# A change to a kernel

A Trainium2 kernel in Tile. Each change is traced through the code before it is run; then its result is given, and at the end why.

## The inputs

From the reference program:

~~~python
D_MODEL = 1024
BATCH = 1
SEQ = 2048
DEPTH = 1
D_MIX = 2 * D_MODEL
D_ATT = D_MIX // 2
ATT_HEAD_DIM = 64
ATT_HEADS = D_ATT // ATT_HEAD_DIM
ATT_STEPS = 128
DILATIONS = (1, 4, 16)
D_SSM = D_MIX - D_ATT
SSM_HEAD_DIM = 64
SSM_HEADS = D_SSM // SSM_HEAD_DIM
SSM_GROUPS = 2
SSM_STATE = 128
CONV_WIDTH = 4
CHUNK = 128
D_CONV = D_SSM + 2 * SSM_GROUPS * SSM_STATE
D_IN_PROJ = 4 * D_ATT + D_SSM + D_CONV + SSM_HEADS
SPLITS = (D_ATT, 2 * D_ATT, 3 * D_ATT, 4 * D_ATT, 4 * D_ATT + D_SSM, 4 * D_ATT + D_SSM + D_CONV)
NORM_EPS = 1e-5
kernel_name = 'hybrid_dilated_attn_ssd_block'
_drawn_inputs = setup_inputs
def setup_inputs(seed: int = 0) -> dict:
    key = jax.random.key(seed)
    ks = jax.random.split(key, 14)
    beta = (8.0 * DEPTH) ** -0.25
    f32 = jnp.float32
    x = jax.random.normal(ks[0], (BATCH, SEQ, D_MODEL), f32)
    col_scale = np.ones((D_IN_PROJ,), np.float32)
    col_scale[2 * D_ATT:3 * D_ATT] = beta
    col_scale[4 * D_ATT + D_SSM:4 * D_ATT + 2 * D_SSM] = beta
    w_in = jax.random.normal(ks[1], (DEPTH, D_MODEL, D_IN_PROJ), f32) * (D_MODEL ** -0.5) * jnp.asarray(col_scale)
    conv_w = jax.random.normal(ks[2], (DEPTH, CONV_WIDTH, D_CONV), f32) * (CONV_WIDTH ** -0.5)
    conv_b = 0.02 * jax.random.normal(ks[3], (DEPTH, D_CONV), f32)
    dt0 = jnp.exp(jax.random.uniform(ks[4], (DEPTH, SSM_HEADS), f32, math.log(1e-3), math.log(1e-1)))
    dt_bias = dt0 + jnp.log(-jnp.expm1(-dt0))
    a_log = jnp.log(jax.random.uniform(ks[5], (DEPTH, SSM_HEADS), f32, 1.0, 16.0))
    d_skip = 1.0 + 0.1 * jax.random.normal(ks[6], (DEPTH, SSM_HEADS), f32)
    att_norm_g = 1.0 + 0.1 * jax.random.normal(ks[7], (DEPTH, D_ATT), f32)
    ssm_norm_g = 1.0 + 0.1 * jax.random.normal(ks[8], (DEPTH, D_SSM), f32)
    w_out = jax.random.normal(ks[9], (DEPTH, D_MIX, D_MODEL), f32) * (D_MIX ** -0.5) * beta
    ln_g = 1.0 + 0.1 * jax.random.normal(ks[10], (DEPTH, D_MODEL), f32)
    ln_b = 0.02 * jax.random.normal(ks[11], (DEPTH, D_MODEL), f32)
    return {'x': x, 'w_in': w_in, 'conv_w': conv_w, 'conv_b': conv_b, 'dt_bias': dt_bias,
            'a_log': a_log, 'd_skip': d_skip, 'att_norm_g': att_norm_g, 'ssm_norm_g': ssm_norm_g,
            'w_out': w_out, 'ln_g': ln_g, 'ln_b': ln_b}
def setup_inputs(seed=0):
    import zlib
    import numpy as np
    out = dict(_drawn_inputs(seed))
    spreads = {}
    factors = {'conv_b': 3.806, 'ln_b': 2.849, 'd_skip': 2.683}
    for name, (base, spread) in spreads.items():
        noise = np.random.default_rng([zlib.crc32(name.encode()), seed]).standard_normal(out[name].shape)
        drawn = base * np.exp(spread * noise) if base else spread * noise
        out[name] = __import__('jax').numpy.asarray(drawn.astype(out[name].dtype))
    for name, factor in factors.items():
        out[name] = (out[name] * factor).astype(out[name].dtype)
    return out
~~~

## The kernel

This version passes the check below. Parts that the changes do not touch are left out, as marked.

~~~python
from contextlib import ExitStack
import numpy as np
import concourse.bass as bass
import concourse.tile as tile
from concourse import mybir
from concourse._compat import with_exitstack
F32 = mybir.dt.float32
F32R = mybir.dt.float32r
AF = mybir.ActivationFunctionType
OP = mybir.AluOpType
PSUM = bass.MemoryType.PSUM
DRAM = bass.MemoryType.DRAM
S = 2048
D = 1024
NR = 16
NJ = 128
BIG = 1.0e30
EPS = 1e-5
RR = [4 * (r % 4) + r // 4 for r in range(NR)]
# ... lines 20 to 22 left out
def hybrid_layer(ctx, tc, xb, xc, w52, wv, wdt, convw, convb, dtb, alog, dskp, gcol, wout,
                 lng, lnb, tabs, cst, out):
    nc = tc.nc
    def dap(t, off, ap):
        return bass.AP(tensor=t.tensor, offset=t.offset + off, ap=ap)
# ... lines 28 to 32 left out
    d_q = [dtile(f"d_q{i}", [128, S]) for i in range(8)]
    d_k = [dtile(f"d_k{i}", [128, S]) for i in range(8)]
    d_za = [dtile(f"d_za{i}", [128, S]) for i in range(8)]
# ... lines 36 to 46 left out
    d_ua = dtile("d_ua", [16, 128, 7, 128])
    d_st = [dtile(f"d_st{i}", [3, 4, S]) for i in range(8)]
    d_wd = [dtile(f"d_wd{i}", [3, 2, S]) for i in range(8)]
# ... lines 50 to 56 left out
    with ExitStack() as c1:
# ... lines 58 to 61 left out
        def home(nm, x, dt=F32R):
            return tp.tile([128, 4, 512], dt, name=f"T{nm}{x}")
        wp = c1.enter_context(tc.tile_pool(name="wp", bufs=1, reuse_waits="tile"))
# ... lines 65 to 70 left out
        def flush():
            while later.get(count[0]):
                later[count[0]].pop(0)()
            count[0] += 1
        class Tokens:
# ... lines 76 to 86 left out
            def load(self, nm, queue, ks=(0, 1, 2, 3), n=4):
                src = xb[self.p, self.BLOCK[nm]]
                few = nm == "R12" and not self.wide
# ... lines 90 to 93 left out
                elif ks[0] == 0:
                    self.r[nm] = home(*self.place[nm], F32)
                for k in ks[::n]:
                    t = self.r["X"][k] if few else self.r[nm][:, k:k + n].rearrange("p k t -> p (k t)")
                    queue.dma_start(t, src[:, 512 * k:512 * (k + n)])
            def at(self, nm, s):
                return self.r["X"][s.start] if nm == "X" else self.r[nm][:, s]
            def minus(self, o, a, b, ks, place=None):
                if place and ks[0] == 0:
                    self.r[o] = home(*place, F32)
                for s in self.cut(ks, (o, a, b)):
                    x, y, z = [self.at(n, s) if n == "X" else self.at(n, s) for n in (o, a, b)]
# ... lines 106 to 108 left out
            def split(self, nm, src, ks):
                if ks[0] == 0:
                    T[nm] = [home(nm, x) for x in "hl"]
                for s in self.cut(ks, (src,)):
                    h, l, r = T[nm][0][:, s], T[nm][1][:, s], self.at(src, s)
                    if src == "X":
                        h, l = h[:, 0], l[:, 0]
                    nc.scalar.copy(h, r)
# ... lines 117 to 126 left out
            def step(self, n, ks=(0, 1, 2, 3)):
                f, *a = self.steps[n]
                place = a.pop() if isinstance(a[-1], tuple) else None
# ... lines 130 to 133 left out
        def column_load(q, ct0, ct1, queue, part=False):
            def load(nm, ct, h):
                q[nm] = wp.tile([128, 4, 128], F32, name="wr", bufs=7)
                queue.dma_start(q[nm], w52[ct][:, 4 * h:4 * h + 4, :])
            def first():
                if not part:
# ... lines 140 to 142 left out
            return steps if part else steps + [lambda: load("A21", ct1, 0)]
        def wide_load(q, s, pool):
            def load(nm, queue, ks=(0, 1, 2, 3)):
                ci, kh = int(nm[1]) - 1, int(nm[2]) - 1
                if ks[0] == 0:
                    q[nm] = pool.tile([128, 4, 256], F32, name=nm) if nm != "A12" else wp.tile([128, 4, 256], F32, name="w4")
                a, b = ks[0], ks[-1] + 1
                queue.dma_start(q[nm][:, a:b].rearrange("p k c -> p (k c)"), wv[s, ci, kh][:, 256 * a:256 * b])
# ... lines 151 to 168 left out
        def column_side(W, q, save, low=nc.gpsimd):
            tt = lambda o, a, b, op=OP.subtract: nc.vector.tensor_tensor(q[o], q[a], q[b], op=op)
            def two(i, nm, ks=(0, 1, 2, 3)):
                s = slice(ks[0], ks[-1] + 1)
                h, l, r = W[i][:, 0, s], W[i][:, 1, s], q[nm][:, s]
                nc.scalar.copy(h, r)
# ... lines 175 to 177 left out
            def sums():
                tt("S1", "A21", "A22", OP.add)
# ... lines 180 to 186 left out
        def column_reload(W, u, q):
            def step(i):
# ... lines 189 to 191 left out
                else:
                    nm = {0: "A11", 2: "A12", 5: "A22"}[i]
                    nc.scalar.copy(t[:, 0], q[nm])
                    nc.gpsimd.tensor_tensor(t[:, 1], q[nm], t[:, 0].bitcast(F32), op=OP.subtract)
# ... lines 196 to 200 left out
        def keep(ps):
            e = ev.tile([128, 512], F32, name="ev")
            nc.scalar.copy(e, ps)
            return e
        def products(W, fin, to=None):
            def mm(ps, i, start=True):
# ... lines 207 to 214 left out
            def put(ci, q, a, e, op=OP.add):
                if to:
                    v = lambda x: x.rearrange("p (s j) -> p s j", j=NJ)
# ... lines 218 to 222 left out
            mm(pa, 0)
            p1 = keep(pa)
            flush()
            mm(pc, 1)
            p5 = keep(pc)
            flush()
            mm(pb, 2)
            put(0, 0, pb, p1)
            flush()
            mm(pa, 3, False)
            u2 = keep(pa)
            flush()
            mm(pc, 4, False)
            put(0, 1, pc, u2)
            flush()
            mm(pd, 5)
            p4 = keep(pd)
            flush()
            mm(pa, 6, False)
# ... lines 242 to 244 left out
        def wide_products(W, fin, ramp=False, more=lambda nm: None):
            def mm(ps, i, start=True):
# ... lines 247 to 250 left out
                for r, k in order:
                    o, t = ps[r // 2][:, 256 * (r % 2):256 * (r % 2) + 256], slice(r * NJ, r * NJ + NJ)
# ... lines 253 to 257 left out
            def put(ci, q, a, e, op=OP.add):
# ... lines 259 to 264 left out
            def first():
                p5.extend(both(mm(pc, 1)))
                more("T1")
                flush()
            def second():
                put(0, 0, mm([ss.tile([128, 512], F32, name="ss") for _ in range(2)], 2), p1)
# ... lines 271 to 273 left out
            p1 = both(mm(pa, 0))
# ... lines 275 to 278 left out
            mm(pa, 3, False)
# ... lines 280 to 282 left out
            mm(pc, 4, False)
# ... lines 284 to 286 left out
            mm(pd, 5)
            p4 = both(pd)
            flush()
            mm(pa, 6, False)
# ... lines 291 to 293 left out
        def fin_v(s, p):
            def f(ci, q, b, e):
                for x in range(2):
                    nc.sync.dma_start(dap(d_v[0], 4 * (8 * p + 4 * q + 2 * b + x) * D + 512 * s + 256 * ci,
                                          [[64 * D, 32], [D, 4], [1, 256]]), e[:, 256 * x:256 * x + 256])
            return f
        def steps_of(p, pool, wd):
            banks = {0: pp.tile([128, 512], F32, name="pp")}
            e = pool.tile([128, 512], F32, name="de")
            def sums(nm):
                c, a, x = {"B11": (0, 0, 0), "T1": (1, 0, None), "B21": (0, 1, 1), "B22": (1, 1, 2)}[nm]
# ... lines 305 to 307 left out
                for k in range(4):
                    for j, w in ((0, 32), (1, 16)):
                        nc.tensor.matmul(ps[0:w, :], wd[:, k + 4 * a, 0:w], T[nm][j][:, k],
                                         start=(a == k == j == 0), stop=(k == 3 and j == 1), skip_group_check=True)
                if x is not None:
                    nc.scalar.copy(e[32 * x:32 * x + 32], ps[0:32])
            def turn():
                ps = ss.tile([128, 512], F32, name="ss")
                for r in range(4):
                    nc.tensor.transpose(ps[:, 96 * r:96 * r + 96], e[0:96, r * NJ:r * NJ + NJ], ident[0:96, 0:96])
                y = pool.tile([128, 3, 4, 32], F32, name="dt4")
                nc.scalar.copy(y, ps[:, 0:384].rearrange("p (r x c) -> p x r c", x=3, r=4))
                add = lambda o, a, b: nc.vector.tensor_tensor(o, a, b, op=OP.add)
                z = y[:, :, :, 0:16]
                add(z, z, y[:, :, :, 16:32])
                add(z[:, 2], z[:, 2], z[:, 0])
                nc.sync.dma_start(d_dt[:, 8 * p:8 * p + 8].rearrange("p (x r) c -> p x r c", x=2), z[:, 1:3])
            return sums, turn
        def split_w(e, hf, raw, t):
            g = gc[:, e:e + 1]
            nc.scalar.activation(t[:, 0], raw, AF.Copy, scale=g)
            nc.vector.scalar_tensor_tensor(t[:, 1], raw, g, t[:, 0].bitcast(F32), op0=OP.mult, op1=OP.subtract)
# ... lines 330 to 335 left out
        def fin_z(p, i):
            def f(ci, q, e):
                nc.scalar.activation(e, e, AF.Silu)
                s = 512 * (2 * p + q)
                nc.sync.dma_start(d_za[i + ci][:, s:s + 512], e)
# ... lines 341 to 346 left out
        def fin_zs(p, i):
            t = cp.tile([128, 16, 2, 8, 8], F32, name="ez", bufs=1)
            def f(ci, q, e):
                nc.scalar.activation(t[:, :, ci, 4 * q:4 * q + 4].rearrange("p n r j -> p r n j"),
                                     e.rearrange("p (r n j) -> p r n j", r=4, j=8), AF.Silu)
                if (ci, q) == (1, 0):
                    nc.sync.dma_start(dap(d_zs[i // 4], 256 * p + i % 4 * 64,
# ... lines 354 to 360 left out
        def conv_tile(i, U):
            u = cp.tile([128, 19, NJ], F32, name="U", bufs=2)
            for tb in range(2):
                nc.gpsimd.dma_start(u[:, 3 + tb:19:4, :], d_cu[i][:, tb].rearrange("p (s j) -> p s j", j=NJ))
            nc.gpsimd.dma_start(u[:, 0, 1:NJ], d_cu[i][:, 1, 3 * NJ:4 * NJ - 1])
            nc.gpsimd.memset(u[:, 0:3, 0:1], 0.0)
            U.append(u)
        def conv_fin(i, U):
            def f(ci, q, e):
                nc.vector.tensor_copy(U[ci][:, 1 + q, 1:NJ], U[ci][:, 17 + q, 0:NJ - 1])
# ... lines 371 to 374 left out
        def conv_steps(U, i):
# ... lines 376 to 380 left out
            def tap(c, j):
                nc.vector.scalar_tensor_tensor(acc[c], U[:, 4 * c + j:4 * c + j + 4, :].rearrange("p s j -> p (s j)"),
                                               cw[:, i, j:j + 1], acc[c], op0=OP.mult, op1=OP.add)
            def last(c):
                if c == 0:
                    out.append(cp.tile([128, 16, NR, 8], F32, name="co", bufs=1))
# ... lines 387 to 393 left out
                if i < 8:
                    t = d_xs[i // 4]
                    nc.sync.dma_start(dap(t, (i % 4) * 128, [[512, 128], [128 * 512, 16], [1, 128]]), o2)
                else:
                    t = d_bc[i % 2]
                    nc.sync.dma_start(dap(t, ((i - 8) // 2) * 128, [[4096, 128], [256, 16], [1, 128]]), o2)
            steps = []
            for c in range(4):
# ... lines 402 to 405 left out
                steps.append((2 + (3 * c + 2) // 2, lambda c=c: last(c)))
            return steps
        def decays(dp):
# ... lines 409 to 415 left out
            bb = lambda a: a[:, None, :].to_broadcast([128, 16, 16])
            v3 = lambda a: a.rearrange("p (n h) -> p n h", h=16)
            xr = dp.tile([128, 16, 16], F32, name="xr")
            for r in range(NR):
                nc.sync.dma_start(xr[8 * r:8 * r + 8], dap(d_dt, r * 16, [[256, 8], [2048, 16], [1, 16]]))
            yield
            nc.vector.tensor_tensor(xr, xr, bb(dtbt), op=OP.add)
# ... lines 423 to 426 left out
            nc.vector.tensor_scalar(z, u, 2.0, None, op0=OP.add)
            nc.vector.reciprocal(z, z)
            nc.vector.tensor_tensor(z, z, u, op=OP.mult)
            yield
            z2 = dp.tile([128, 16, 16], F32, name="z2")
            nc.vector.tensor_tensor(z2, z, z, op=OP.mult)
            h = dp.tile([128, 16, 16], F32, name="h")
            nc.vector.tensor_scalar(h, z2, 2.0 / 17, 2.0 / 15, op0=OP.mult, op1=OP.add)
            for m in (13, 11, 9, 7, 5, 3, 1):
                nc.vector.tensor_tensor(h, h, z2, op=OP.mult)
                nc.vector.tensor_scalar(h, h, 2.0 / m, None, op0=OP.add)
                if m in (11, 7, 3):
                    yield
            nc.vector.tensor_tensor(h, h, z, op=OP.mult)
            nc.vector.tensor_scalar(xr, xr, 0.0, None, op0=OP.max)
            nc.vector.tensor_tensor(dts, xr, h, op=OP.add)
            yield
            nc.scalar.activation(al, al, AF.Exp)
            nc.vector.tensor_scalar(al, al, -1.0, None, op0=OP.mult)
            adt = dp.tile([128, 16, 16], F32, name="adt")
            nc.vector.tensor_tensor(adt, dts, bb(al), op=OP.mult)
# ... lines 448 to 464 left out
            nc.sync.dma_start(dap(d_cs, 0, [[128, 128], [128 * 128, 2], [1, 128]]), cst2)
        def copy_v(s, b):
            o = (b % 4 * 512 + b // 4 * 16) * D + 512 * s
            nc.gpsimd.dma_start(dap(d_v[1], b * 128 * D + 512 * s, [[16 * D, 8], [D, 16], [1, 512]]),
                                dap(d_v[0], o, [[64 * D, 8], [D, 16], [1, 512]]))
        b64 = lambda a, n, g: a[:, n, 8 * g:8 * g + 8][:, :, None].to_broadcast([128, 8, 64])
# ... lines 471 to 479 left out
        def ssd_decay(A):
            n, g = A["n"], A["g"]
            A["csb"] = csb = sd.tile([128, 8, 128], F32, name="csb", bufs=1)
            nc.scalar.dma_start(csb, dap(d_cs, (n * 16 + g * 8) * 128, [[0, 128], [128, 8], [1, 128]]))
        def ssd1(A):
# ... lines 485 to 489 left out
            nc.vector.tensor_tensor(h64(xdt), h64(px), b64(dts, n, g), op=OP.mult)
# ... lines 491 to 493 left out
            if n < 15:
                A["bs"] = bs = [sd.tile([128, 128], F32R, name=f"bs{p}", bufs=b) for p, b in (("h", 2), ("l", 1))]
                nc.scalar.copy(bs[0], pb[:, 0:128])
                A["xde"] = xde = sd.tile([128, 512], F32, name="xde")
                nc.gpsimd.tensor_tensor(h64(xde), h64(xdt), b64(een, n, g), op=OP.mult)
# ... lines 499 to 502 left out
        def ssd2(A):
            n, g, csb, mt, pb = [A[k] for k in ("n", "g", "csb", "mt", "pb")]
            nc.scalar.activation(mt, mt, AF.Exp, scale=-1.0)
            nc.vector.tensor_tensor(pb[:, 256:384], pb[:, 128:256], tri, op=OP.mult)
            if n < 15:
                nc.vector.tensor_tensor(A["bs"][1], pb[:, 0:128], A["bs"][0].bitcast(F32), op=OP.subtract)
            nc.vector.tensor_tensor(mt, mt, pb[:, 256:384][:, None, :].to_broadcast([128, 8, 128]), op=OP.mult)
            if n < 15:
                A["xds"] = xds = [sd.tile([128, 512], F32R, name=f"xde{p}") for p in "hl"]
                nc.scalar.copy(xds[0], A["xde"])
# ... lines 513 to 518 left out
        def ssd3(A):
            g = A["g"]
            A["xd"] = xd = sd.tile([128, 4, 128], F32, name="xd")
            A["zt"] = zt = sd.tile([128, 2, 4, 64], F32, name="zt", bufs=1)
            nc.scalar.dma_start(zt, d_zs[g][A["n"]])
        def ssd4(A):
            n, g, xdt, mt, xd = [A[k] for k in ("n", "g", "xdt", "mt", "xd")]
            if n:
# ... lines 527 to 531 left out
                nc.vector.tensor_tensor(y, v4(po), y, op=OP.mult)
                if n < 15:
                    nc.gpsimd.tensor_tensor(h64(H[g]), h64(H[g]), b64(dec, n, g), op=OP.mult)
# ... lines 535 to 539 left out
            for c in range(4):
                nc.vector.scalar_tensor_tensor(xd[:, c], A["xs"][:, c], dsk[:, 4 * g + c:4 * g + c + 1],
                                               pd[:, 128 * c:128 * c + 128], op0=OP.mult, op1=OP.add)
            if n:
                nc.gpsimd.tensor_tensor(xd, xd, y, op=OP.add)
        def ssd5(A):
            n, g, xd, zt = [A[k] for k in ("n", "g", "xd", "zt")]
            if n < 15:
# ... lines 548 to 551 left out
                if n:
                    nc.vector.tensor_tensor(H[g], H[g], pst, op=OP.add)
# ... lines 554 to 556 left out
            nc.vector.tensor_tensor(yz, yz, zt.rearrange("p h c l -> p c h l"), op=OP.mult)
# ... lines 558 to 572 left out
        def ssd_plan():
            nonlocal sd, H
            cps.close()
            sd = c1.enter_context(tc.tile_pool(name="sd", bufs=1, side="right", reuse_waits="tile"))
# ... lines 577 to 579 left out
            for i, at in enumerate(spots):
                n0 = at - count[0]
# ... lines 582 to 592 left out
        def ask(m, n, queue):
# ... lines 594 to 596 left out
            if kind == "v":
                if n == 1 and ph == 1 and i == 1:
                    f = wide_load(Q.setdefault(m + 1, {}), i, vr)
                    for t, nm in ((0, "A11"), (0, "A21"), (1, "A22"), (1, "A12")):
                        after(t, lambda nm=nm: f(nm, queue))
# ... lines 602 to 606 left out
            for t, f in zip(times, column_load(Q.setdefault(m + n, {}), ct, ct + 1, queue, ph == 2)):
# ... lines 608 to 628 left out
        E = mybir.EngineType
        cps, sub = ExitStack(), ExitStack()
        cp = cps.enter_context(tc.tile_pool(name="cpa", bufs=1, side="right", reuse_waits="tile"))
        with tc.manual_schedule(engines={E.PE, E.DVE, E.Activation, E.Pool}):
# ... lines 633 to 659 left out
            nc.scalar.copy(wdr[:, :, 0:16], wdraw)
# ... lines 661 to 688 left out
            for m, (ph, (kind, i)) in enumerate(jobs):
                p = ph % 2
                if m + 1 < len(jobs):
                    prepare(m)
                    if jobs[m + 1][0] != ph:
                        tok = Tokens(jobs[m + 1][0] % 2)
                        for t, nm in ((0, "R12"), (1, "R11"), (3, "R22"), (5, "R21")):
                            after(t, lambda nm=nm, k=tok: k.load(nm, nc.gpsimd))
# ... lines 697 to 701 left out
                if kind == "v":
# ... lines 703 to 710 left out
                    more = lambda nm, m=m, dt=dt: [dt[0](n) for n in MORE.get(m, {}).get(nm, ())]
# ... lines 712 to 748 left out
    with ExitStack() as c2:
        qk = [c2.enter_context(tc.tile_pool(name=f"qk{i}", bufs=1, side="right", reuse_waits="tile")) for i in range(2)]
        stp = c2.enter_context(tc.tile_pool(name="stp", bufs=2, side="right", reuse_waits="tile"))
        cm_ = c2.enter_context(tc.tile_pool(name="cm", bufs=1, side="right", reuse_waits="tile"))
        psN = c2.enter_context(tc.tile_pool(name="psN", bufs=1, space=PSUM, reuse_waits="tile"))
        io = c2.enter_context(tc.tile_pool(name="io", bufs=1, reuse_waits="tile"))
        psS = c2.enter_context(tc.tile_pool(name="psS", bufs=4, space=PSUM, reuse_waits="tile"))
        psT = c2.enter_context(tc.tile_pool(name="psT", bufs=2, space=PSUM, reuse_waits="tile"))
        f2 = lambda a: a.rearrange("p r j -> p (r j)")
        f4 = lambda a: a.rearrange("p a b j -> p (a b j)")
        def load_pair(pr):
            A = {"pr": pr, "num": [], "tab": {}, "v": {}, "vs": {}}
            A["st"] = stp.tile([128, 192], F32, name="st")
            return A
        def load_x(A, x):
            t = qk[A["pr"] % 2].tile([128, NR, NJ], F32, name=x)
            nc.gpsimd.dma_start(f2(t), (d_q if x == "q" else d_k)[A["pr"]])
            A[x] = {0: t} if x == "q" else t
        def load_tab(A, d, queue=nc.sync):
            pr = A["pr"]
            tb = A["tab"][d] = io.tile([128, 2, (128, 320, 320)[d]], F32, name=f"tb{d}", bufs=1)
            c0 = (0, 128, 448)[d]
            queue.dma_start(tb, tabs[2 * pr:2 * pr + 2, :, c0:c0 + tb.shape[2]].rearrange("h p c -> p h c"))
        def load_v(A, x, d):
            o, t, c0 = int(x == "vs"), io.tile([128, 16, 128], F32, name=x, bufs=3), A["pr"] * 128
            A[x][d] = t
            if d == 0:
                for j in range(4):
                    nc.gpsimd.dma_start(t[j:128:4], dap(d_v[0], j * D + c0, [[64 * D, 32], [4 * D, 16], [1, 128]]))
            else:
                nc.gpsimd.dma_start(t[:, 0:16 - o], dap(d_v[d % 2], 64 * o * D + c0,
# ... lines 780 to 789 left out
        def first(d, qd, b):
            return d == 0 or qd == 0 and (d == 1 or b == 0)
# ... lines 792 to 804 left out
        def cols(d, qd, half, i):
            w = 128 if first(d, qd, 2 * i + half) else 192
            return slice(384 - w, 384) if i else slice(0, w)
        def keys(A, d, qd, bq, h, a):
            k, f = A["k"][64 * h:64 * h + 64], first(d, qd, bq)
            if d == 0:
                return k[:, 4 * qd + bq, :]
            w = 16 if d == 1 else 4
            j = 2 * w * (qd if d == 1 else 4 * qd + bq)
# ... lines 814 to 816 left out
        def scores(A, d, qd, half):
            P = io.tile([128, 2, 512], F32, name="P", bufs=3)
            tab = A["tab"][d]
            sp = [psS.tile([128, 512], F32, name="S") for h in range(2)]
            for i in range(2):
                blk, cs = 4 * qd + 2 * i + half, cols(d, qd, half, i)
                for h in range(2):
                    for a in range(2):
                        o, kv = sp[h][64 * a:64 * a + 64, cs], keys(A, d, qd, 2 * i + half, h, a)
# ... lines 826 to 829 left out
            for h in range(2):
                for i in range(2):
                    blk, cs = 4 * qd + 2 * i + half, cols(d, qd, half, i)
                    t = tab[:, h, 0:128] if cs.stop - cs.start == 128 else tab[:, h, 128:320]
                    nc.vector.tensor_tensor_reduce(P[:, h, cs], sp[h][:, cs], t, -0.125, 3.0e38, OP.add, OP.min,
                                                   accum_out=stat(A, 0, d, h, blk))
            for h in range(2):
                for i in range(2):
                    blk, cs = 4 * qd + 2 * i + half, cols(d, qd, half, i)
# ... lines 839 to 847 left out
        def transposes(d, qd, half, P):
# ... lines 849 to 852 left out
            pt = io.tile([128, 2, 2, 128], F32, name="PT", bufs=4)
            nc.vector.tensor_copy(pt, tp)
            new = [i for i in range(2) if not first(d, qd, 2 * i + half)]
            if not new:
                return pt, None
            tc_ = psT.tile([128, 2, 2, 128], F32, name="T")
            for h in range(2):
                nc.tensor.transpose(tc_[:, 0, h], P[:, h, 128:256], ident)
            pc = io.tile([128, 2, 128], F32, name="PC", bufs=2)
            rows = slice(64 * new[0], 128)
            nc.vector.tensor_copy(pc[rows], tc_[rows, 0])
            return pt, pc
        def values(A, d, qd, half, pts):
            pt, pc = pts
            if half == 0:
                if qd == 0:
                    A["num"].append(cm_.tile([128, NR, NJ], F32, name="num", bufs=6))
                A["N"] = [psN.tile([128, 512], F32, name=f"N{i}") for i in range(2)]
            num, v, vs = A["num"][d], A["v"][d], A["vs"].get(d)
            at = lambda bq: 4 * bq + qd if d == 1 else 4 * qd + bq
            out = lambda i, h, lo, hi: A["N"][i][64 * h:64 * h + 64, 128 * half + lo:128 * half + hi]
            def mm(o, l, r, start):
                nc.tensor.matmul(o, l, r, start=start, stop=True, skip_group_check=True)
            for i in range(2):
                m = at(2 * i + half)
                if first(d, qd, 2 * i + half):
                    for h in range(2):
                        mm(out(i, h, 0, 128), v[:, m, 64 * h:64 * h + 64], pt[:, h, i], half == 0)
                    continue
                for a in range(2):
                    for h in range(2):
                        w = (v, vs)[a != i][:, m - (a == i == 0 or a != i), 64 * h:64 * h + 64]
                        mm(out(i, h, 64 * a, 64 * a + 64), w, pt[:, h, i, 64 * a:64 * a + 64], half == 0 and a == 0)
            for a in range(2):
                for i in range(2):
                    m, rows = at(2 * i + half), slice(64 * i, 64 * i + 64)
                    if first(d, qd, 2 * i + half):
                        continue
                    for h in range(2):
                        w = v[rows, m - i] if a == i else vs[rows, m - 2 * i]
                        mm(out(i, h, 64 * a, 64 * a + 64), w[:, 64 * h:64 * h + 64],
                           pc[rows, h, 64 * a:64 * a + 64], False)
            if half == 1:
# ... lines 896 to 902 stand in the diff
                    else:
                        j = 8 * (4 * qd + 2 * i)
                        nc.scalar.copy(num[:, :, j:j + 16].rearrange("p r (n j) -> p n r j", j=4),
                                       nm.rearrange("p (n r j) -> p n r j", r=16, j=4))
        def statistics(A, part):
            pr, st, dst = A["pr"], A["st"], d_st[A["pr"]]
            w = (128, 64)[part]
            ps = psT.tile([128, 512], F32, name="T")
            nc.tensor.transpose(ps[0:w, 0:128], st[:, 128 * part:128 * part + w], ident)
            t = cm_.tile([128, 128], F32, name="sT", bufs=1)
            rows, j = ((slice(64, 128), 16), (slice(0, 64), 4))[part]
            if part == 0:
                nc.scalar.copy(t[0:64], ps[0:64, 0:128])
            nc.scalar.copy(t[rows].rearrange("p (r a j) -> p a r j", a=2, j=j),
                           ps[rows, 0:128].rearrange("p (a r j) -> p a r j", a=2, j=j))
            if part == 0:
                nc.sync.dma_start(dap(dst, 0, [[128, 64], [1, 128]]), t[0:64])
                for n in range(4):
                    nc.sync.dma_start(dap(dst, 4 * S + 32 * n, [[512, 16], [128, 4], [1, 32]]),
                                      t[64 + 16 * n:80 + 16 * n].rearrange("b (s j) -> b s j", j=32))
            else:
                for kh in range(4):
                    nc.sync.dma_start(dap(dst, (8 + kh) * S, [[8, 16], [128, 16], [1, 8]]),
                                      t[16 * kh:16 * kh + 16].rearrange("b (r j) -> b r j", j=8))
        def gather(A):
            cm = A["cm"] = cm_.tile([128, 3, 2, 32], F32, name="cm")
            (nc.sync if A["pr"] == 7 else nc.gpsimd).dma_start(cm, dap(d_st[A["pr"]], 0, [[32, 128], [2 * S, 6], [1, 32]]))
        def weights(A, part):
            m_, s_ = A["cm"][:, :, 0], A["cm"][:, :, 1]
            if part == 0:
                mm = A["mm"] = cm_.tile([128, 32], F32, name="mm")
# ... lines 934 to 948 stand in the diff
            eng = nc.vector if last else nc.gpsimd
            pv = lambda a: a.rearrange("p r (n j) -> p r n j", j=8)
# ... lines 951 to 960 stand in the diff
            elif k < 5:
                eng.tensor_tensor(A["wb"], A["wb"], A["acc"], op=OP.add)
                A["acc"] = A["wb"]
            elif last:
                for i in range(4):
                    u7.append(io.tile([128, 2, 2, 128], F32, name="PT", bufs=4).rearrange("p a b t -> p (a b) t"))
                    eng.tensor_tensor(u7[i].rearrange("p n (r j) -> p r n j", j=8), pv(A["acc"])[:, :, 4 * i:4 * i + 4],
                                      pv(zt7)[:, :, 4 * i:4 * i + 4], op=OP.mult)
            else:
                zt = cm_.tile([128, NR, NJ], F32, name="wb", bufs=3)
# ... lines 971 to 978 stand in the diff
        def big(name, dt=F32R):
            pool, n = ring[name]
            return f2(pool.tile([128, NR, NJ], dt, name=name.split("_")[0], bufs=n))
        def load_w(e, hf, name=None):
            if name:
                W[e] = big(name).rearrange("p (a c) -> p a c", a=2)
            s = slice(0, D) if hf is None else slice(hf * 512, hf * 512 + 512)
            nc.gpsimd.dma_start(W[e][:, :, s], d_wo[e][:, :, s])
        def row():
            return f2(io.tile([128, 2, 512], F32, name="P", bufs=3))
        def part(t, a):
            return t[:, a * D:a * D + D].rearrange("p (c t) -> p c t", t=128)
        def fetch_raw(n, br, u=None):
            u = raw[n, br] = (row() if u is None else u).rearrange("p (c t) -> p c t", t=128)
            queue = nc.gpsimd if (n, br) in ((0, 0), (1, 0)) else nc.sync
            if br:
                for g in range(2):
                    queue.dma_start(u[:, 4 * g:4 * g + 4], d_us[g][n])
            else:
                queue.dma_start(u[:, 0:7], d_ua[n])
        def split(n, br, cs=slice(0, 8), parts=(0, 1)):
            if (n, br) not in SP:
                SP[n, br] = free.pop(0)
            u, t = raw[n, br], SP[n, br]
            if not br and cs.stop == 8:
                nc.vector.tensor_copy(u[:, 7, :], u7[n // 4][:, n % 4])
            if 0 in parts:
                nc.scalar.copy(part(t, 0)[:, cs], u[:, cs])
            if 1 in parts:
                (nc.gpsimd if (n, br) == (0, 1) else nc.vector).tensor_tensor(
                    part(t, 1)[:, cs], u[:, cs], part(t, 0)[:, cs].bitcast(F32), op=OP.subtract)
        def squares(n, br):
            u = raw.pop((n, br))
            nc.scalar.activation(u, u, AF.Square)
            tbs.append(tbs.pop(0))
            sr[n, br] = f2(io.tile([128, 2, 128], F32, name=tbs[0], bufs=1))[:, 0:128]
            nc.vector.tensor_reduce(sr[n, br], u.rearrange("p c t -> p t c"), axis=mybir.AxisListType.X, op=OP.add)
        def residual(n):
            o = O[n] = os_[n // 2][:, n % 2 * D:n % 2 * D + D] if n < 4 else O.pop(n - 4)
            (nc.gpsimd if n < 2 else nc.scalar if n < 4 else nc.sync).dma_start(o, xc[n * 128:(n + 1) * 128, :])
        def scaled(n):
            nc.scalar.activation(O[n], O[n], AF.Copy, scale=ALPHA)
        raw, sr, tbs = {}, {}, ["tb1", "tb2"]
        banks = [("S", psS), ("S", psS), ("S", psS), ("S", psS), ("T", psT), ("T", psT)]
        pns = ["N0", "N1"]
        def product(n, br, hf):
            t = SP[n, br]
            uh, ul = part(t, 0), part(t, 1)
            s = slice(hf * 512, hf * 512 + 512)
            name, pool = banks[0]
            banks.append(banks.pop(0))
            ps = pool.tile([128, 512], F32, name=name)
            for e in range(8):
                wh, wl = W[8 * br + e][:, 0, s], W[8 * br + e][:, 1, s]
                nc.tensor.matmul(ps, uh[:, e, :], wh, start=(e == 0), stop=False)
                nc.tensor.matmul(ps, uh[:, e, :], wl, start=False, stop=False)
                nc.tensor.matmul(ps, ul[:, e, :], wh, start=False, stop=(e == 7))
            if hf:
                free.append(SP.pop((n, br)))
                return ps
            pns.append(pns.pop(0))
            pn = psN.tile([128, 512], F32, name=pns[0])
            nc.tensor.matmul(pn[:, 0:1], sr.pop((n, br)), one, start=True, stop=True)
            r = small[:, 8 * n + br:8 * n + br + 1]
            nc.scalar.activation(r, pn[:, 0:1], AF.Sqrt, bias=epst, scale=1.0 / D)
            nc.vector.reciprocal(r, r)
            return ps
        def add(n, br, hf, ps):
            r, o = small[:, 8 * n + br:8 * n + br + 1], O[n][:, hf * 512:hf * 512 + 512]
            nc.vector.scalar_tensor_tensor(o, ps, r, o, op0=OP.mult, op1=OP.add)
        def norm(n):
            o = O[n]
            stt = small[:, 128 + 12 * (n % 2):140 + 12 * (n % 2)].rearrange("p (h c) -> p h c", h=2)
            for hf in range(2):
                nc.vector.bn_stats(stt[:, hf], o[:, hf * 512:hf * 512 + 512])
            mv = small[:, 8 * n + 2:8 * n + 4]
            nc.vector.bn_aggr(mv, stt)
            sd_ = small[:, 8 * n + 4:8 * n + 5]
            nc.scalar.activation(sd_, mv[:, 1:2], AF.Sqrt, bias=epst)
            nc.vector.reciprocal(sd_, sd_)
            rows = out[n * 128:(n + 1) * 128]
            if n == 15:
                for s in (slice(0, 512), slice(512, D)):
                    nc.vector.scalar_tensor_tensor(o[:, s], o[:, s], mv[:, 0:1], lg[:, s], op0=OP.subtract,
                                                   op1=OP.mult)
                    nc.vector.scalar_tensor_tensor(o[:, s], o[:, s], sd_, lb[:, s], op0=OP.mult, op1=OP.add)
                    nc.sync.dma_start(rows[:, s], o[:, s])
                return
            nc.vector.tensor_scalar(o, o, mv[:, 0:1], sd_, op0=OP.subtract, op1=OP.mult)
            nc.gpsimd.tensor_tensor(o, o, lg, op=OP.mult)
            nc.gpsimd.tensor_tensor(o, o, lb, op=OP.add)
            nc.sync.dma_start(rows, o)
        O = {}
        pairs = {}
        STEPS = {(0, 0, 0): (None, "v", 0, 2), (0, 0, 1): (None, "vs", 0, 2), (1, 0, 0): (0, "q", 1),
                 (1, 1, 0): (1, "k", 1), (1, 2, 0): (2, "v", 1, 0), (1, 3, 0): (3, None, 0), (2, 0, 0): (None, "v", 1, 1),
# ... lines 1075 to 1087 stand in the diff
                    if i == 0:
                        pairs[0] = load_pair(0)
                        load_tab(pairs[0], 0, nc.gpsimd)
                        load_x(pairs[0], "q")
                        load_x(pairs[0], "k")
                        for k in range(3):
                            if k:
                                load_tab(pairs[0], k, nc.gpsimd)
                            load_v(pairs[0], "v", k)
                            if k:
                                load_v(pairs[0], "vs", k)
                        permute(pairs[0], 1)
                    if (d, qd, half) == (0, 0, 0):
                        permute(pairs[pr], 2)
                    pts[i] = scores(pairs[pr], d, qd, half)
                    if i < 4:
                        warm(pairs[0])
                if 0 <= i - TA < len(todo):
                    pr, d, qd, half = todo[i - TA]
                    pts[i - TA] = transposes(d, qd, half, pts[i - TA])
                if i > TA:
                    pr, d, qd, half = todo[i - TA - 1]
                    values(pairs[pr], d, qd, half, pts.pop(i - TA - 1))
                    if (d, qd, half) == (1, 3, 1):
                        statistics(pairs[pr], 0)
                    if (d, qd, half) == (2, 3, 1):
# ... lines 1114 to 1126 stand in the diff
                    if pr == 7 and at == (2, 1, 0):
                        split(0, 1, parts=(1,))
                    if at in STEPS:
                        k, x, nx, *dd = STEPS[at]
                        if pr == 7 and k is None and d == 0:
                            x = None
                        if pr and k is not None:
                            combine(pairs[pr - 1], k)
                        if x and pr + nx < 8 and (pr or nx):
                            if dd:
                                load_v(pairs[pr + nx], x, dd[0])
                            else:
                                load_x(pairs[pr + nx], x)
                    if pr == 7 and at in ((1, 0, 0), (1, 0, 1)):
                        load_v(pairs[7], ("v", "vs")[half], 2)
                    if at == (2, 2, 0) and pr < 7:
                        permute(pairs[pr + 1], 1)
                    if pr < 7:
                        continue
                    for e, hf, name in LOADS.get(at, ()):
                        load_w(e, hf, name)
                    if at == (2, 3, 0):
                        os_.append(big("k_1", F32))
                        for n in range(2):
                            residual(n)
                    if at == (2, 0, 0):
                        zt7 = cm_.tile([128, NR, NJ], F32, name="num", bufs=6)
                        nc.gpsimd.dma_start(f2(zt7), d_za[7])
                        X = big("ex", F32)
# ... lines 1156 to 1161 stand in the diff
            free.append(big("ex"))
            fetch_raw(2, 1)
# ... lines 1164 to 1171 stand in the diff
                     ((0, 0), (1, 0), (2, 0), (0, 1), (1, 1), (2, 1), (3, 0), (3, 1))]
            items += [(k, hf) for k in range(8, 32) for hf in range(2)]
            splits = {0: 2, 3: 3, 5: 5, 7: 6, 11: 7, 12: 8, 13: 9}
            splits.update({2 * k - 5: k for k in range(10, 32)})
            adds = []
            for i, (k, hf) in enumerate(items):
                n, br = ops[k]
                ps = product(n, br, hf)
                adds.append((n, br, hf, ps))
                if i == 2:
                    for j in range(2):
                        scaled(j)
                    add(*adds.pop(0))
                    add(*adds.pop(0))
                    for j in range(3):
                        combine(A, j)
                    load_w(0, 0, "num")
                    fetch_raw(3, 1)
                    residual(2)
                    residual(3)
                if i > 4:
                    while adds:
                        add(*adds.pop(0))
                if br == 0 and hf:
                    norm(n)
# ... lines 1197 to 1202 stand in the diff
                    if j >= 7 and j + 1 < 32 and ops[j + 1][1]:
                        residual(ops[j + 1][0])
                        scaled(ops[j + 1][0])
                if i == 3:
                    fetch_raw(0, 0)
                    for j in range(2, 4):
                        scaled(j)
                    for j in range(3, 6):
                        combine(A, j)
                        if j < 5:
                            add(*adds.pop(0))
                if i == 4:
                    for e, name in enumerate(("num", "vs", "v", "wb", "num", "wb", "num")):
                        load_w(1 + e, 0, name)
                        if e == 2:
                            fetch_raw(1, 0)
                    for e in range(8):
                        load_w(e, 1)
                    lgb = big("wb", F32)
                    lg, lb = lgb[:, 0:D], lgb[:, D:2 * D]
                    nc.sync.dma_start(lg, dap(lng, 0, [[0, 128], [1, D]]))
                    nc.sync.dma_start(lb, dap(lnb, 0, [[0, 128], [1, D]]))
                    split(0, 0)
                    while adds:
                        add(*adds.pop(0))
                    squares(0, 0)
                    fetch_raw(2, 0)
def _tables():
    slopes = (2.0 ** (-8.0 * np.arange(1, 17) / 16)).astype(np.float32)
    p = np.arange(128)
    t = np.zeros((16, 128, 768), np.float32)
    def fill(lo, qpos, kpos, dil):
        steps = qpos - kpos
        ok = (steps >= 0) & (steps <= 128)
        for h in range(16):
            t[h, :, lo:lo + steps.shape[1]] = np.where(ok, np.float32(-8.0) * slopes[h] * (steps * dil).astype(np.float32),
                                                       np.float32(-8.0 * BIG))
    fill(0, p[:, None], p[None, :], 16)
    c = np.arange(192)
    for lo, dil, within, kw in ((128, 4, 4 * (p % 16) + p % 64 // 16, 16 * (p % 64 // 16) + 4 * (p % 4) + p % 16 // 4),
                                (448, 1, 16 * (p % 4) + np.array(RR)[p % 64 // 4],
                                 16 * (p % 4) + np.array(RR)[p % 64 // 4])):
# ... lines 1245 to 1256 left out
def _arrays(x, w_in, conv_w, conv_b, dt_bias, a_log, d_skip, att_norm_g, ssm_norm_g, w_out, ln_g, ln_b):
    A = {}
# ... lines 1259 to 1261 left out
    A["xc"] = x0.reshape(16, 8, 16, 1024)[:, :, RR].transpose(0, 2, 1, 3).reshape(S, 1024)
# ... lines 1263 to 1278 left out
def kernel(**inputs):
# ... lines 1280 to 1285 left out
    args.append(nc.dram_tensor("out_0_dram", (S, D), F32, kind="ExternalOutput").ap())
# ... lines 1287 to 1290 left out
    return np.ascontiguousarray(got.reshape(16, 16, 8, 1024)[:, RR].transpose(0, 2, 1, 3).reshape(1, S, 1024))
~~~

## The check

Each version is built for the chip and then run in the instruction-level simulator with its race detector on. The run must end, and the outputs must be finite and agree with the reference within bounds. A version can fail by a data race, a semaphore race, a deadlock, NaN or inf, wrong values, a read of memory that it has not written, or a refusal by the build. The simulator fills memory that was never written with NaN and refuses most reads of bytes that still belong to an earlier tile. Tile gives a tile its slot at its first write; tiles of one tag take their slots in the order in which the code first writes them, while other ready work may be reordered; a deadlock over slots is found when the kernel is built. The race detector takes semaphore waits and drains, with what follows from them, as order. Queue order serves between TensorE's matmuls and transposes, except in the row-tile case below; on another engine it does not order a compute instruction's write after an earlier compute instruction's read, whatever the distance. It also counts as data races, when nothing orders them, two engines on one PSUM bank and 32-partition quadrant, reads included; two matmuls from different row tiles of one tiling mode into one bank and quadrant; and two Pool instructions in which different Q7 cores both read or both write the same 16 partitions, the cores being counted from each operand's start partition. A wait on an engine's compute instruction covers its earlier compute instructions. Most reads of SBUF or PSUM bytes last written under another tensor's name are refused, padding included.

## Change 1, to the kernel above

~~~diff
--- before.py
+++ after.py
@@ -896,7 +896,8 @@
                 for i in range(2):
                     nm = A["N"][i][:, 0:256]
                     if d == 0:
-                        nc.scalar.copy(f2(num[:, 4 * qd + 2 * i:4 * qd + 2 * i + 2, :]), nm)
+                        copy = nc.vector.tensor_copy if i else nc.scalar.copy
+                        copy(f2(num[:, 4 * qd + 2 * i:4 * qd + 2 * i + 2, :]), nm)
                     elif d == 1:
                         o = num.rearrange("p (b s) (n a j) -> p n b a s j", b=4, a=2, j=16)[:, qd, 2 * i:2 * i + 2]
                         nc.scalar.copy(o, nm.rearrange("p (b a s j) -> p b a s j", b=2, a=2, s=4))
@@ -934,15 +935,25 @@
                 nc.vector.tensor_tensor(mm, m_[:, 0], m_[:, 1], op=OP.min)
                 nc.vector.tensor_tensor(mm, mm, m_[:, 2], op=OP.min)
                 nc.vector.tensor_tensor(m_, mm[:, None, :].to_broadcast([128, 3, 32]), m_, op=OP.subtract)
+            mm = A["mm"]
+            if part == 1:
                 nc.scalar.activation(m_, m_, AF.Exp)
-                return
-            mm = A["mm"]
-            nc.vector.tensor_tensor(s_, s_, m_, op=OP.mult)
-            nc.vector.tensor_tensor(mm, s_[:, 0], s_[:, 1], op=OP.add)
-            nc.vector.tensor_tensor(mm, mm, s_[:, 2], op=OP.add)
-            nc.vector.reciprocal(mm, mm)
-            nc.vector.tensor_tensor(m_, m_, mm[:, None, :].to_broadcast([128, 3, 32]), op=OP.mult)
-            nc.sync.dma_start(dap(d_wd[A["pr"]], 0, [[32, 128], [2 * S, 3], [1, 32]]), m_)
+                nc.vector.tensor_tensor(s_, s_, m_, op=OP.mult)
+                nc.vector.tensor_tensor(mm, s_[:, 0], s_[:, 1], op=OP.add)
+                nc.vector.tensor_tensor(mm, mm, s_[:, 2], op=OP.add)
+            if part == 2:
+                nc.vector.reciprocal(mm, mm)
+                nc.vector.tensor_tensor(m_, m_, mm[:, None, :].to_broadcast([128, 3, 32]), op=OP.mult)
+                nc.sync.dma_start(dap(d_wd[A["pr"]], 0, [[32, 128], [2 * S, 3], [1, 32]]), m_)
+        def broadcast(A, d):
+            wb = A["w", d] = cm_.tile([128, NR, NJ], F32, name="wb", bufs=3)
+            if d and A["pr"] < 7:
+                nc.vector.memset(wb[:, 0, 0:1], 0.0)
+            for h in range(2):
+                nc.sync.dma_start(f2(wb[64 * h:64 * h + 64]), dap(d_wd[A["pr"]], (d * 2 + h) * S, [[0, 64], [1, S]]))
+        def keep_u(A, queue):
+            queue.dma_start(dap(d_ua, A["pr"] * 128, [[7 * 128, 128], [128 * 7 * 128, 16], [1, 128]]),
+                            A["u"].rearrange("p (n t) -> p n t", t=128))
         def combine(A, k):
             pr = A["pr"]
             last = pr == 7
@@ -951,10 +962,9 @@
             pu = lambda a: a.rearrange("p (n r j) -> p r n j", r=NR, j=8)
             if k in (0, 1, 3):
                 d = k - k // 2
-                wb = A["wb"] = cm_.tile([128, NR, NJ], F32, name="wb", bufs=3)
-                for h in range(2):
-                    nc.sync.dma_start(f2(wb[64 * h:64 * h + 64]),
-                                      dap(d_wd[pr], (d * 2 + h) * S, [[0, 64], [1, S]]))
+                if last:
+                    broadcast(A, d)
+                wb = A["wb"] = A.pop(("w", d))
                 eng.tensor_tensor(wb, A["num"][d], wb, op=OP.mult)
                 if k == 0:
                     A["acc"] = wb
@@ -971,8 +981,9 @@
                 nc.sync.dma_start(f2(zt), d_za[pr])
                 u = f2(cm_.tile([128, NR, NJ], F32, name="wb", bufs=3))
                 eng.tensor_tensor(pu(u), pv(A["acc"]), pv(zt), op=OP.mult)
-                (nc.gpsimd if pr == 6 else nc.sync).dma_start(dap(d_ua, pr * 128, [[7 * 128, 128], [128 * 7 * 128, 16], [1, 128]]),
-                                  u.rearrange("p (n t) -> p n t", t=128))
+                A["u"] = u
+                if pr == 6:
+                    keep_u(A, nc.gpsimd)
         ring = {"ex": (io, 3), "v": (io, 3), "vs": (io, 3), "num": (cm_, 6), "wb": (cm_, 3)}
         ring.update({f"{x}_{i}": (qk[i], 1) for x in "qk" for i in range(2)})
         W, SP, u7, free, os_ = {}, {}, [], [], []
@@ -1075,13 +1086,13 @@
                  (2, 1, 0): (4, "vs", 1, 1), (2, 2, 0): (5, None, 0)}
         LOADS = {(0, 0, 0): ((8, None, "k_0"),), (1, 0, 1): ((9, None, "q_0"),), (1, 1, 0): ((10, None, "ex"),),
                  (1, 2, 0): ((11, None, "vs"),), (1, 2, 1): ((12, 0, "q_1"),), (1, 3, 0): ((13, 0, "v"),),
-                 (2, 0, 0): ((14, 0, "v"), (15, 0, "vs")), (2, 1, 0): ((12, 1, None), (13, 1, None)),
-                 (2, 1, 1): ((14, 1, None), (15, 1, None))}
+                 (2, 0, 0): ((14, 0, "v"), (15, 0, "vs")), (2, 2, 0): ((12, 1, None), (13, 1, None)),
+                 (2, 2, 1): ((14, 1, None), (15, 1, None))}
         todo = [(pr, d, qd, half) for pr in range(8) for d in range(3) for qd in range(4) for half in range(2)]
         pts = {}
         TA = 2
         E = mybir.EngineType
-        with tc.manual_schedule(engines={E.PE, E.DVE, E.Activation, E.Pool}):
+        with tc.manual_schedule(engines={E.PE, E.DVE, E.Activation, E.Pool, E.SP}):
             for i in range(len(todo) + TA + 1):
                 if i < len(todo):
                     pr, d, qd, half = todo[i]
@@ -1114,13 +1125,17 @@
                         statistics(pairs[pr], 1)
                         gather(pairs[pr])
                     at = d, qd, half
-                    if pr and at in ((0, 2, 1), (0, 3, 0)):
-                        weights(pairs[pr - 1], qd - 2)
+                    if pr and at in ((0, 2, 1), (0, 3, 0), (0, 3, 1)):
+                        weights(pairs[pr - 1], 2 * qd + half - 5)
                     if at == (0, 0, 0) and pr < 7:
                         pairs[pr + 1] = load_pair(pr + 1)
+                        if pr > 1:
+                            keep_u(pairs[pr - 2], nc.sync)
                     if pr and at == (0, 3, 0):
                         load_tab(pairs[pr], 2)
-                    if pr < 7 and at in ((1, 0, 0), (2, 1, 0)):
+                    if pr and at in ((0, 3, 1), (1, 1, 0), (1, 2, 1)):
+                        broadcast(pairs[pr - 1], d + (at == (1, 2, 1)))
+                    if pr < 7 and at in ((1, 1, 1), (2, 1, 0)):
                         load_tab(pairs[pr + 1], d - 1)
                     if pr == 7 and at in ((2, 0, 1), (2, 1, 0)):
                         split(0, 1, slice(4 * qd, 4 * qd + 4), (0,))
@@ -1156,6 +1171,7 @@
                         for j in range(2):
                             fetch_raw(j, 1, X[:, j * D:j * D + D])
                         free += [big("num"), big("num")]
+        with tc.manual_schedule(engines={E.PE, E.DVE, E.Activation, E.Pool}):
             A = pairs[7]
             small = stp.tile([128, 192], F32, name="st")
             os_.append(X)
@@ -1164,8 +1180,6 @@
             squares(0, 1)
             split(1, 1)
             squares(1, 1)
-            weights(A, 0)
-            weights(A, 1)
             ops = [(n, 1) for n in range(4)] + [(n, 0) for n in range(4)]
             ops += [(n, br) for n in range(4, 16) for br in (1, 0)]
             items = [(4 * j + k, hf) for j in range(2) for k, hf in
@@ -1197,6 +1211,9 @@
                 if i in splits:
                     j = splits[i]
                     split(*ops[j])
+                    if i == 0:
+                        for n in range(3):
+                            weights(A, n)
                     squares(*ops[j])
                     for m in (j + 2,) if 4 < j < 30 else ():
                         fetch_raw(*ops[m])
~~~

### Trace

1. The hunks, in order.
- `values`, d == 0: the copy out of `A["N"][1]` moves to VectorE; `N0` stays on ScalarE.
- `weights`: split into parts 0, 1 and 2. `broadcast` (tag `wb`, 3 slots, SP DMAs, a VectorE memset for d > 0) and `keep_u` (writes `d_ua`) are new.
- `combine`, k in (0, 1, 3): takes `A.pop(("w", d))`; only pair 7 broadcasts inside.
- `combine`, k == 5: the store to `d_ua` is removed; `A["u"] = u` is kept, and `keep_u` runs only if `pr == 6`.
- `LOADS`: second halves of W 12 to 15 move to (2,2,0) and (2,2,1).
- `manual_schedule` gains SP.
- Loop: three `weights` calls, `keep_u(pairs[pr - 2], nc.sync)`, `broadcast` calls, and `load_tab` at (1,1,1).
- Tail: a second `manual_schedule` without SP; pair 7's `weights` moves to i == 0 of `items`.

2. PSUM copies. Do the two engines meet in one bank? `N0` and `N1` are separate PSUM tiles, and under Tile two live tiles never share a bank. VectorE reads 256 fp32 columns of PSUM and writes fp32 SBUF, which is legal. The two outputs cover disjoint row pairs `4*qd+2*i` of `num`. Closed.

3. Weights order. `2 * qd + half - 5` gives 0 at (0,2,1), 1 at (0,3,0) and 2 at (0,3,1). `mm` is written in part 0 and fetched as `A["mm"]` later. Part 2 writes `d_wd` in code before `broadcast(pairs[pr - 1], 0)` at the same (0,3,1), so Tile sees the read after the write. Closed.

4. Broadcast indices. At (0,3,1) d = 0; at (1,1,0) d = 1 + False = 1; at (1,2,1) d = 1 + True = 2. The pops are k = 0 at (1,0,0), k = 1 at (1,1,0), where the broadcast stands above `STEPS`, and k = 3 at (1,3,0), with `3 - 3 // 2` = 2. Every key exists before its pop. Pair 7 makes the tile just before each pop.

5. Could SP, now in code order, wait on a `wb` slot whose release stands behind it?
- Pair q: w0 takes A and w1 takes B. k = 2 puts the sum in B, releasing A. w2 takes a free slot C. k = 4 leaves the sum in C and releases B. At k = 5, `zt` and `u` take the two free slots.
- Next pair: w0 takes C or `zt`'s slot, both released by k = 5 on Pool. w1 takes the other. w2 at (1,2,1) needs `u`'s slot or the one that k = 2 released at (1,2,0). For q ≤ 4, `keep_u` was queued on SP at (0,0,0), well before.
- The memset for d > 0 makes VectorE wait for the slot; the releasing Pool work was queued earlier and needs only earlier work.
No cycle follows from the printed lines.

6. Table loads. `tb0` for pair pr + 1 is loaded at (1,1,1); its last reader, `scores` with d == 0 of pair pr, was issued earlier, since scores run three items ahead. `tb1` at (2,1,0) follows all d == 1 scores. `tb2` at (0,3,0) precedes d == 2 scores. Each SP wait is on work already queued.

7. W halves. `load_w(12, 1, None)` and its companions write a half of a tile whose first half was loaded at (1,2,1) through (2,0,0); (2,2,0) comes later and before `product`. Closed.

8. Does every pair's `u` still reach `d_ua`? Old code stored it in `combine` for each pair 0 to 6. New calls:
- `if at == (0, 0, 0) and pr < 7:` contains `if pr > 1: keep_u(pairs[pr - 2], nc.sync)`. By hand: pr = 2 stores pair 0; pr = 3, pair 1; pr = 4, pair 2; pr = 5, pair 3; pr = 6, pair 4. At pr = 7 the outer test is false, so pair 5 is not stored there.
- `if pr == 6: keep_u(A, nc.gpsimd)` inside `combine`, where `pr = A["pr"]`, stores pair 6 only.
Could another line store pair 5? `combine(pairs[5], 5)` runs at loop pr = 6, (2,2,0), and there `A["pr"]` is 5, so it only sets `A["u"]`. `keep_u` is a new name, and unchanged left-out lines cannot call it. Pair 5 has no store.

9. The consequence. `d_ua` is `[16, 128, 7, 128]`; index 5 of the third axis (offset 5 * 128, 128 wide, all 16 n and 128 partitions) stays unwritten. `fetch_raw(n, 0)` does `queue.dma_start(u[:, 0:7], d_ua[n])`, first for n = 0 at i == 3 of `items`. That reads the unwritten block; its memory holds the NaN fill, and `split(0, 0)` would carry it into the matmuls. Only index 7 is filled separately, from `u7`.

10. Tail. `weights(A, n)` for n = 0 to 2 at i == 0 precedes `combine(A, j)` at i == 2, so `d_wd[7]` is written before its broadcast. `small` and `sr` are untouched by it. The second schedule context leaves SP as before. No earlier failure appears.

11. Weighing. The slot and order questions close. The missing store for pair 5 is certain on every schedule: the first read of `d_ua[0]` takes bytes that nothing wrote. The forecast is a read of never-written memory; if the simulator lets the DMA through, the same fault would show as NaN.

Verdict before the run: it reads memory that it has not written, or goes out of bounds (chance of passing: 3 in 100).

### Result

The version produced NaN or inf.

~~~text
NonfiniteError: d_ua_111 has 16384 nan elements, 14.285714285714285%
~~~

## Trying a fix

Step 8 found it: at pr = 7 the outer `pr < 7` bars `keep_u(pairs[5], nc.sync)`. The message's 16384 elements are one 128 x 128 block in `d_ua[n]`, one of seven pairs, hence 14.2857 percent. The call needs its own condition, without `pr < 7`.

~~~diff
--- before.py
+++ after.py
@@ -1130,6 +1130,6 @@
                     if at == (0, 0, 0) and pr < 7:
                         pairs[pr + 1] = load_pair(pr + 1)
-                        if pr > 1:
-                            keep_u(pairs[pr - 2], nc.sync)
+                    if pr > 1 and at == (0, 0, 0):
+                        keep_u(pairs[pr - 2], nc.sync)
                     if pr and at == (0, 3, 0):
                         load_tab(pairs[pr], 2)
~~~

Pairs 0 to 5 are now stored at loop pr = 2 to 7 and pair 6 by `combine`, so all seven blocks exist before `fetch_raw(0, 0)`. Pair 5's `u` is set at (2, 2, 0) of pr = 6. The new SP store holds its `wb` slot a little longer, but stands ahead of pair 6's broadcasts, as for earlier pairs. The remaining risk is a fault in the moved tail that the NaN hid. Chance of passing: 88 in 100.

The patched version passed the check.

The run confirms that the call for pr = 7 was the missing piece, and no second fault showed behind it; the patched version was not run on a chip. The patch cures the fault: pair 5's data now reaches `d_ua`, and the change's delayed stores on SP stay. It gives up no part of the change. The moved copies, weights and table loads passed together, but no run tested them alone.

## Why change 1 failed

The deciding rule comes from the code and the stated NaN fill: `fetch_raw` takes all seven blocks of `d_ua[n]`, so each block needs a store before it. In the kernel before the change, `combine` made that store for every pair from 0 to 6 at its last step, and no `pr < 7` stood around its call in the loop. By the code a chip would be harmed too: pair 5's channels would come from whatever DRAM held (not run).

The trace in hindsight. Step 8 decided it and holds: it ran `keep_u` by hand for pr = 2 to 7. Step 9, which placed the first read at `fetch_raw` for n = 0, fits the slice that the message counts.

Step 11 ranked "a read of never-written memory" first and NaN as the alternative; the result was a NonfiniteError, so the alternative is how the fault showed.

Step 8 inferred, soundly, that left-out lines cannot call a new name. The failing run had settled step 5's slot argument by its finished build; the patched version ran to the end, with pair 5's store also on SP. The trace named no second fault, and none showed.

To carry over. When a store is moved out of a per-item helper into a software-pipelined loop with a lag, list the items stored for each trip up to the last, including any guard such as `pr < 7` inherited from the enclosing block, and compare the list with what the reader takes.
